# A change to a kernel

A Trainium2 kernel in Tile. Each change is traced through the code before it is run; then its result is given, and at the end why.

## The inputs

From the reference program:

~~~python
D_MODEL = 1024
BATCH = 1
SEQ = 1024
DEPTH = 1
A_HEADS = 4
A_HEAD_DIM = 64
A_WIDTH = A_HEADS * A_HEAD_DIM
IDX_HEADS = 4
IDX_DIM = 64
TOPK_MAX = 256
B_GROUPS = 4
B_WIDTH = 256
B_GROUP_DIM = B_WIDTH // B_GROUPS
CHUNK = 128
C_HEADS = 4
C_HEAD_DIM = 32
C_V_DIM = 2 * C_HEAD_DIM
C_WIDTH = C_HEADS * C_V_DIM
N_BRANCH = 3
D_FF = 4 * D_MODEL
Q_BLOCK = 128
EPS = 1e-6
NEG = -1e30
IN_SIZES = (
    A_WIDTH, A_WIDTH, A_WIDTH,
    IDX_HEADS * IDX_DIM, IDX_DIM, IDX_HEADS,
    2 * B_WIDTH,
    C_HEADS * 2 * C_HEAD_DIM,
    C_HEADS * 2 * C_HEAD_DIM,
    C_WIDTH,
    N_BRANCH * D_MODEL,
)
N_IN = sum(IN_SIZES)
kernel_name = "hybrid_dsa_gmlp_diffattn_gated"
_first_inputs = setup_inputs
_narrow_inputs = setup_inputs
~~~

The reference program's inputs, by name, type and shape:

~~~text
x: float32 [1, 1024, 1024]
attn_norm_g: float32 [1, 1024]
w_in: float32 [1, 1024, 5444]
idx_k_norm_g: float32 [1, 64]
idx_k_norm_b: float32 [1, 64]
sgu_norm_g: float32 [1, 256]
sgu_norm_b: float32 [1, 256]
sgu_w_s: float32 [1, 4, 128, 128]
sgu_b_s: float32 [1, 4, 128]
diff_lambda: float32 [1, 4, 32]
diff_subln_g: float32 [1, 64]
w_branch_a: float32 [1, 256, 1024]
w_branch_b: float32 [1, 256, 1024]
w_branch_c: float32 [1, 256, 1024]
w_out: float32 [1, 1024, 1024]
mlp_norm_g: float32 [1, 1024]
w_ff1: float32 [1, 1024, 4096]
w_ff2: float32 [1, 4096, 1024]
final_norm_g: float32 [1024]
~~~

## The kernel

This version passes the check below. Parts that the changes do not touch are left out, as marked.

~~~python
import math
from contextlib import ExitStack
import concourse.bass as bass
import concourse.tile as tile
from concourse import mybir
from concourse.masks import make_identity
# ... lines 7 to 12 stand in the diff
P = 128
S = 1024
D = 1024
NT = S // P
KC = D // P
# ... lines 18 to 25 left out
O_AQ, O_AK, O_AV, O_IQ, O_IK, O_B, O_CQ, O_CK, O_CV, O_G = (
    0, 256, 512, 768, 1024, 1092, 1604, 1860, 2116, 2372)
IKW = 68
def trunk_kernel(tc, x, attn_g, w_in, ikg, ikb, sgug, sgub, sguw, sgubs, dlam, dsub,
                 wba, wbb, wbc, w_out, mlp_g, w_ff1, w_ff2, fin_g, out):
    nc = tc.nc
    x, w_in, sguw, sgubs, dlam = x[0], w_in[0], sguw[0], sgubs[0], dlam[0]
    w_br = {"a": wba[0], "b": wbb[0], "c": wbc[0]}
    w_out, w_ff1, w_ff2, out = w_out[0], w_ff1[0], w_ff2[0], out[0]
    with ExitStack() as top:
        cst = top.enter_context(tc.tile_pool(name="cst", bufs=1, reuse_waits="tile"))
        bigctx = top.enter_context(ExitStack())
# ... lines 38 to 49 stand in the diff
            br, bh, bl = bufs
            shape = [P, kc, nb]
            sz = "%d" % (kc * nb)
            raw = pool.tile(shape, F32, name="wr", tag="wr" + sz, bufs=br)
            dma(raw, src[k0:k0 + kc * P, c0:c0 + nb].rearrange("(k p) n -> p k n", p=P))
            H = pool.tile(shape, F32R, name="wh", tag="wh" + sz, bufs=bh)
            L = pool.tile(shape, F32R, name="wl", tag="wl" + sz, bufs=bl)
            nc.scalar.copy(H, raw)
            nc.gpsimd.tensor_tensor(L, raw, hi(H), op=ALU.subtract)
            return H, L
        def mm(ps, pairs):
            n = len(pairs)
            for i, (st, mv) in enumerate(pairs):
                nc.tensor.matmul(ps, st, mv, start=(i == 0), stop=(i == n - 1))
        def split_pairs(chunks):
            pairs = []
# ... lines 66 to 72 stand in the diff
        nc.vector.memset(nhalf, -0.5)
        def rstd_of(ms, shape, name):
            r = small(shape, name)
            nc.gpsimd.tensor_tensor(r, ms, nhalf[:, 0:shape[1]], op=ALU.pow)
# ... lines 77 to 84 left out
        def to_T(hn, i, TH, TL, tpool):
            half, c = divmod(i, 4)
            for cg in range(2):
                tp = tpool.tile([P, 4, P], F32, name="tp", tag="tp")
                for k in range(4):
                    nc.tensor.transpose(tp[:, k, :], hn[:, (4 * cg + k) * P:(4 * cg + k + 1) * P], ident)
                dH = TH[half][:, 4 * cg:4 * cg + 4, c * P:(c + 1) * P]
                dL = TL[half][:, 4 * cg:4 * cg + 4, c * P:(c + 1) * P]
                nc.scalar.copy(dH, tp)
                nc.vector.tensor_tensor(dL, tp, hi(dH), op=ALU.subtract)
        def big_pair(name):
# ... lines 96 to 124 stand in the diff
                return load_slab(wp, w_in, 0, c0, 8, P, W1)
            xts = []
            g_bc = stk("g_bc", F32)
            for i in range(NT):
                xt = ebuf("xt") if i % 2 == 0 else ebuf("xt")
                dma(xt, x[i * P:(i + 1) * P, :])
# ... lines 131 to 177 stand in the diff
                nc.vector.bn_stats(st6, ikn[:, i, :])
                nc.vector.bn_aggr(mv[:, i, :], st6)
                store_v(ps, "c", i)
            cm = p1.tile([P, 2 * S], BF16, name="cm")
# ... lines 182 to 189 stand in the diff
            sb_bc = p1.tile([P, 256], F32, name="sb_bc")
            dma(sg_bc, sgug[0].partition_broadcast(P))
            dma(sb_bc, sgub[0].partition_broadcast(P))
            subg = p1.tile([P, 1], F32, name="subg")
# ... lines 194 to 202 stand in the diff
            for i in range(NT):
                nc.vector.tensor_scalar(ikn[:, i, :], ikn[:, i, :], mv[:, i, 0:1], ikrs[:, i:i + 1],
                                        op0=ALU.subtract, op1=ALU.mult)
            nc.vector.tensor_tensor(ikn, ikn, ikg_bc.unsqueeze(1).to_broadcast([P, NT, 64]), op=ALU.mult)
            nc.vector.tensor_tensor(ikn, ikn, ikb_bc.unsqueeze(1).to_broadcast([P, NT, 64]), op=ALU.add)
            KS1 = stk("iKH")
            KS2 = stk("iKL")
            for g in range(2):
                tp = pst.tile([P, 4, P], F32, name="tp", tag="tp")
# ... lines 212 to 218 left out
            def new_scr(name):
                return [[dram.tile([P, S], F32, name="%s%d%d" % (name, j, l)) for l in range(2)] for j in range(2)]
            def proj_T(c0, scr, lo0=0):
                for jt in range(2):
                    w_ = load_st(c0 + jt * P)
                    for half in range(2):
                        lo = lo0 if half == 0 else 0
# ... lines 226 to 233 stand in the diff
                        dma(scr[jt][0][:, cs], hi(H[:, 0:w]))
                        dma(scr[jt][1][:, cs], hi(L[:, 0:w]))
                        yield
# ... lines 237 to 247 left out
            def cmask(i, n):
                return cm[:, S - P * i:S - P * i + n]
            def index_head(h):
                j, r = divmod(h, 2)
                Q = stk("iQ")
                dma(hi(Q[0:64, 256:S]), iq_s[j][0][r * 64:(r + 1) * 64, 256:S])
# ... lines 254 to 267 stand in the diff
                index_head(h)
            pr = small([P, 2, 32], "lpr", 1)
            nc.vector.tensor_tensor(pr[:, 0, :], lq[:, 0, :], lq[:, 1, :], op=ALU.mult)
            nc.vector.tensor_tensor(pr[:, 1, :], lq[:, 2, :], lq[:, 3, :], op=ALU.mult)
# ... lines 272 to 277 left out
            M = {}
            NQ = len(QT)
            ON_ACT = (7, 4, 3)
            thr = p1.tile([P, NQ], F32, name="selthr")
            def to_float(K, tag):
                t = small([P, NQ], "selt", 2, I32)
                f = small([P, NQ], tag, 2, I32)
# ... lines 285 to 290 stand in the diff
                K = small([P, NQ], "selK", 1, I32)
                nc.vector.memset(K, INT_MIN)
                for b in range(31, -1, -1):
                    cand = small([P, NQ], "selc", 2, I32)
                    if b == 31:
                        nc.vector.memset(cand, 0)
                    else:
                        nc.vector.tensor_scalar(cand, K, 1 << b, None, op0=ALU.bitwise_or)
# ... lines 299 to 305 stand in the diff
                                                 accum_out=cnt[:, a:a + 1])
                        else:
                            nc.vector.tensor_scalar(junk[:, 0:P * (i + 1)], sc[i], th, None,
                                                    op0=ALU.is_lt, op1=ALU.add, accum_out=cnt[:, a:a + 1])
# ... lines 310 to 313 left out
                lo = small([P, NQ], "sello", 1, I32)
                hi_ = small([P, NQ], "selhi", 1, I32)
                K1 = small([P, NQ], "selK1", 1, I32)
# ... lines 317 to 323 left out
                nc.vector.tensor_scalar(hi_, hi_, 16, None, op0=ALU.logical_shift_left)
                nc.vector.tensor_tensor(K1, hi_, lo, op=ALU.bitwise_or)
                f1 = to_float(K1, "self")
                cnt = small([P, NQ], "selcnt", 2)
# ... lines 328 to 334 stand in the diff
                nc.vector.tensor_scalar(ge, cnt, float(TOPK), None, op0=ALU.is_ge)
# ... lines 336 to 356 stand in the diff
            def pv_pair(Pt, j, V, finish):
                O = pso.tile([P, 256], F32, name="O", tag="O")
                last = 2 * j + 1
                for m_ in range(j + 1):
                    blocks = [(kt, q) for kt in (2 * m_, 2 * m_ + 1) for q in range(2) if kt <= 2 * j + q]
                    w = len(blocks) * P
                    tp = pst.tile([P, 4, P], F32, name="tp", tag="tp")
                    order = sorted(range(len(blocks)), key=lambda b: -blocks[b][1])
                    def tr(b):
                        kt, q = blocks[b]
                        return nc.tensor.transpose(tp[:, b, :], Pt[q][:, kt * P:(kt + 1) * P], ident)
                    first = tr(order[0])
                    with tc.issue_after(first.ins):
# ... lines 370 to 377 stand in the diff
                        a = 0 if kt == 2 * m_ else 256
                        q0 = P if kt == last else 0
# ... lines 380 to 399 stand in the diff
                for h in range(4):
                    Qs, Ks = [], []
                    for sub in range(2):
                        hs = 2 * h + sub
                        j, r = divmod(hs, 4)
                        Q, Kk = stk("cQ"), stk("cK")
# ... lines 406 to 412 left out
                    for j in range(4):
                        Pt, r1s = [], []
                        for q in range(2):
                            i = 2 * j + q
# ... lines 417 to 428 stand in the diff
                            cc = small([P, 1], "ccc")
                            nc.vector.reciprocal(r1, s1)
                            nc.vector.reciprocal(r2, s2_)
                            nc.vector.scalar_tensor_tensor(cc, s1, neglam, r2, op0=ALU.mult, op1=ALU.mult)
                            nc.vector.scalar_tensor_tensor(E1[:, 0:n], E2[:, 0:n], cc, E1[:, 0:n],
                                                           op0=ALU.mult, op1=ALU.add)
                            Pt.append(E1)
                            r1s.append(r1)
# ... lines 437 to 461 stand in the diff
                                                axis=mybir.AxisListType.X, op=ALU.add)
                        ms = small([P, 4], "oms")
# ... lines 464 to 510 stand in the diff
                    ve = small([P, 1], "veb")
                    nc.vector.bn_stats(st6, gv)
# ... lines 513 to 515 left out
                    nc.vector.tensor_scalar(gv, gv, mv_[:, 0:1], r, op0=ALU.subtract, op1=ALU.mult)
                    nc.gpsimd.tensor_tensor(gv, gv, sg_bc, op=ALU.mult)
# ... lines 518 to 529 stand in the diff
                        ps = mmps()
# ... lines 531 to 585 stand in the diff
                    rs = slice(r * 64, r * 64 + 64)
                    Q, K1, K2 = stk("aQ"), stk("aK1"), stk("aK2")
                    dma(hi(Q[0:64, :]), aq_s[jq][0][rs, :])
# ... lines 589 to 593 left out
                    dma(hi(V), vscr["a"][h].rearrange("p k e -> p (k e)"))
                    for j in range(4):
                        Pt = []
# ... lines 597 to 626 stand in the diff
                        return False
                return True
            def run_all(g):
                while next(g, 0) is None:
                    pass
            sel = selection()
# ... lines 633 to 639 stand in the diff
                more = next(ca, 0) is None
                next(sel, 0)
                next(fill, 0)
                k += 1
# ... lines 644 to 679 stand in the diff
                return psm.tile([P, 512], F32, name="mm2", tag="mm2")
            x3 = [p2.tile([P, D], F32, name="x3_%d" % i) for i in range(NT)]
            h2 = [p2.tile([P, 8, 512], F32R, name="h2H%d" % i) for i in range(2)]
# ... lines 683 to 687 left out
            def wo_pairs(i, slab, k0):
                half, c = divmod(i, 4)
                cs = slice(c * P, (c + 1) * P)
# ... lines 691 to 717 left out
            fp = ph.enter_context(tc.tile_pool(name="fp", bufs=1, reuse_waits="tile", side="right"))
            FG = 4
            NG = D_FF // (FG * P)
            WF = (3, 5, 5)
# ... lines 722 to 760 left out
def kernel(**inputs):
# ... lines 762 to 768 left out
    for name in _INS:
        a = _np.ascontiguousarray(inputs[name])
        arrays[f"in_{name}_dram"] = a
        args.append(nc.dram_tensor(f"in_{name}_dram", a.shape, _mybir.dt.from_np(a.dtype), kind="ExternalInput").ap())
# ... lines 773 to 779 stand in the diff
~~~

## The check

Each version is built for the chip and then run in the instruction-level simulator with its race detector on. The run must end, and the outputs must be finite and agree with the reference within bounds. A version can fail by a data race, a semaphore race, a deadlock, NaN or inf, wrong values, a read of memory that it has not written, or a refusal by the build. The simulator fills memory that was never written with NaN and refuses most reads of bytes that still belong to an earlier tile. Tile gives a tile its slot at its first write; tiles of one tag take their slots in the order in which the code first writes them, while other ready work may be reordered; a deadlock over slots is found when the kernel is built.

## Change 1, to the kernel above

~~~diff
--- before.py
+++ after.py
@@ -7,6 +7,7 @@
 F32 = mybir.dt.float32
 F32R = mybir.dt.float32r
 BF16 = mybir.dt.bfloat16
+F16 = mybir.dt.float16
 I32 = mybir.dt.int32
 AF = mybir.ActivationFunctionType
 ALU = mybir.AluOpType
@@ -38,12 +39,12 @@
         big = bigctx.enter_context(tc.tile_pool(name="big", bufs=4, reuse_waits="tile", side="right"))
         wpctx = bigctx.enter_context(ExitStack())
         wp = wpctx.enter_context(tc.tile_pool(name="wp", bufs=1, reuse_waits="tile", side="right"))
-        sm = top.enter_context(tc.tile_pool(name="sm", bufs=1, reuse_waits="tile"))
         dram = top.enter_context(tc.tile_pool(name="dram", bufs=1, space=bass.MemoryType.DRAM))
         def dma(dst, src):
             nc.sync.dma_start(dst, src)
+        spool = [None]
         def small(shape, name, bufs=4, dtype=F32):
-            return sm.tile(shape, dtype, name=name, tag=name, bufs=bufs)
+            return spool[0].tile(shape, dtype, name=name, tag=name, bufs=bufs)
         def hi(t):
             return t.bitcast(F32)
         def load_slab(pool, src, k0, c0, kc, nb, bufs):
@@ -66,7 +67,7 @@
             for sh, sl, mh, ml in chunks:
                 pairs += [(sh, mh), (sh, ml), (sl, mh)]
             return pairs
-        W1 = (2, 2, 2)
+        W1 = (2, 3, 3)
         ident = cst.tile([P, P], F32, name="ident")
         make_identity(nc, ident)
         nhalf = cst.tile([P, 8], F32, name="nhalf")
@@ -96,29 +97,42 @@
             Hs = [big.tile([P, 8, 512], F32R, name=name + "H", tag="big") for _ in range(2)]
             Ls = [big.tile([P, 8, 512], F32R, name=name + "L", tag="big") for _ in range(2)]
             return Hs, Ls
-        m_b = [dram.tile([P, S], F32, name="m_b%d" % j) for j in range(8)]
-        t_g = {z: [dram.tile([P, S], F32, name="t_%s%d" % (z, j)) for j in range(8)] for z in "ac"}
+        t_g = {z: [dram.tile([P, S], F32, name="t_%s%d" % (z, j)) for j in range(8)] for z in "abc"}
+        y_s = {z: [[dram.tile([P, S], F32, name="y_%s%d%d" % (z, l, c)) for c in range(2)] for l in range(2)]
+               for z in "abc"}
         hH, hL = big_pair("h")
         with ExitStack() as ph:
             p1 = ph.enter_context(tc.tile_pool(name="p1", bufs=1, reuse_waits="tile"))
+            spool[0] = p1
             psm = ph.enter_context(tc.tile_pool(name="psm", bufs=3, space=bass.MemoryType.PSUM))
-            pss = ph.enter_context(tc.tile_pool(name="pss", bufs=1, space=bass.MemoryType.PSUM))
+            pss = ph.enter_context(tc.tile_pool(name="pss", bufs=2, space=bass.MemoryType.PSUM))
             pst = ph.enter_context(tc.tile_pool(name="pst", bufs=2, space=bass.MemoryType.PSUM))
             pso = ph.enter_context(tc.tile_pool(name="pso", bufs=1, space=bass.MemoryType.PSUM))
             def stk(name, dtype=F32R):
                 return p1.tile([P, S], dtype, name=name, tag="stk", bufs=6)
-            NE = 3
+            NE = 4
             def ebuf(name, dtype=F32):
                 return p1.tile([P, S], dtype, name=name, tag="E", bufs=NE)
-            def s2(name, shape=(P, 512), dtype=F32):
-                return p1.tile(list(shape), dtype, name=name, tag="s2", bufs=8)
+            def eu(name, dtype=F32):
+                return p1.tile([P, 1088], dtype, name=name, tag="Eu", bufs=2)
+            def ring(tag, bufs, n, dt=F32):
+                def f(name, shape=(P, n), dtype=dt):
+                    return p1.tile(list(shape), dtype, name=name, tag=tag, bufs=bufs)
+                return f
+            st2 = ring("st", 4, 512)
+            g1 = ring("g", 4, 256)
+            pt = ring("pt", 4, 512, F32R)
+            oa = ring("oa", 7, 256)
+            sja = ring("sja", 1, S, BF16)
+            sjd = ring("sjd", 1, S, BF16)
+            sjp = ring("sjp", 1, S, F16)
             YW = 2176
             def ybuf(name, dtype=F32R):
-                return p1.tile([P, YW], dtype, name=name, tag="y", bufs=4)
-            def yT_tiles(name):
-                return [ybuf(name + s)[:, 0:2 * S].rearrange("p (c n) -> p c n", c=2) for s in ("H", "L")]
+                return p1.tile([P, YW], dtype, name=name, tag="y", bufs=2)
             def mmps():
                 return psm.tile([P, 512], F32, name="mm", tag="mm")
+            def spsum():
+                return pss.tile([P, 512], F32, name="S", tag="S")
             def load_cols(c0):
                 return [load_slab(wp, w_in, 512 * i, c0, 4, 256, W1) for i in range(2)]
             def load_st(c0):
@@ -131,47 +145,54 @@
                 xts.append(xt)
                 if i == 0:
                     dma(g_bc, attn_g[0].partition_broadcast(P))
-                    cvk = []
+                    cv_parts = []
+                    for alloc, k0, kn in ((ybuf, 0, 6), (eu, 6, 2)):
+                        pair = [alloc(nm, F32R)[:, 0:kn * 324].rearrange("p (k n) -> p k n", k=kn)
+                                for nm in ("cvH", "cvL")]
+                        cv_parts.append((k0, kn, pair))
                     for s in range(2):
-                        raw = wp.tile([P, 4, 256], F32, name="wr", tag="wr1024", bufs=2)
+                        raw = wp.tile([P, 4, 256], F32, name="wr", tag="wr1024", bufs=W1[0])
                         dma(raw, w_in[512 * s:512 * s + 512, O_CV:O_CV + 256].rearrange("(k p) n -> p k n", p=P))
-                        raw2 = s2("rik", (P, 4, IKW))
+                        raw2 = st2("rik", (P, 4, IKW))
                         dma(raw2, w_in[512 * s:512 * s + 512, O_IK:O_IK + IKW].rearrange("(k p) n -> p k n", p=P))
-                        H = ybuf("cvH")[:, 0:1296].rearrange("p (k n) -> p k n", k=4)
-                        L = ybuf("cvL")[:, 0:1296].rearrange("p (k n) -> p k n", k=4)
-                        for src, lo, hi_ in ((raw, 0, 256), (raw2, 256, 324)):
-                            nc.scalar.copy(H[:, :, lo:hi_], src)
-                            nc.gpsimd.tensor_tensor(L[:, :, lo:hi_], src, hi(H[:, :, lo:hi_]), op=ALU.subtract)
-                        cvk.append((H, L))
+                        for k0, kn, (H, L) in cv_parts:
+                            a, b = max(k0, 4 * s), min(k0 + kn, 4 * s + 4)
+                            if a >= b:
+                                continue
+                            for src, lo, hi_ in ((raw, 0, 256), (raw2, 256, 324)):
+                                sv = src[:, a - 4 * s:b - 4 * s, :]
+                                dH, dL = H[:, a - k0:b - k0, lo:hi_], L[:, a - k0:b - k0, lo:hi_]
+                                nc.scalar.copy(dH, sv)
+                                nc.gpsimd.tensor_tensor(dL, sv, hi(dH), op=ALU.subtract)
+                    cvk = {k: (H[:, k - k0, :], L[:, k - k0, :]) for k0, kn, (H, L) in cv_parts
+                           for k in range(k0, k0 + kn)}
                 junk = stk("junk", F32)
                 rms_apply(xt, g_bc, xt, junk)
                 to_T(xt, i, hH, hL, pst)
-            def tok_chunks(i, slabs, n0=0, n1=256):
+            def cols(slabs):
+                return {k: (slabs[k // 4][0][:, k % 4, :], slabs[k // 4][1][:, k % 4, :]) for k in range(KC)}
+            def tok_chunks(i, ws):
                 half, c = divmod(i, 4)
-                ch = []
-                for k in range(KC):
-                    H, L = slabs[k // 4]
-                    ch.append((hH[half][:, k, c * P:(c + 1) * P], hL[half][:, k, c * P:(c + 1) * P],
-                               H[:, k % 4, n0:n1], L[:, k % 4, n0:n1]))
-                return ch
+                cs = slice(c * P, (c + 1) * P)
+                return [(hH[half][:, k, cs], hL[half][:, k, cs]) + ws[k] for k in range(KC)]
             def tr_chunks(half, w, lo=0):
                 H, L = w
                 return [(H[:, k, :], L[:, k, :], hH[half][:, k, lo:512], hL[half][:, k, lo:512])
                         for k in range(KC)]
             vscr = {"c": dram.tile([4, P, 8, P], F32, name="cvs"), "a": dram.tile([4, P, 8, P], F32, name="avs")}
             def store_v(ps, key, i):
-                vt = s2("vt", (P, 4, 2, 64), F32R)
+                vt = st2("vt", (P, 4, 2, 64), F32R)
                 pv = ps[:, 0:256].rearrange("p (h e) -> p h e", h=4)
                 nc.scalar.copy(vt[:, :, 0, :], pv)
                 nc.vector.tensor_tensor(vt[:, :, 1, :], pv, hi(vt[:, :, 0, :]), op=ALU.subtract)
                 dma(vscr[key].rearrange("h p k e -> p h k e")[:, :, i, :],
                     hi(vt).rearrange("p h l e -> p h (l e)"))
-            ikn = s2("ikn", (P, NT, 64))
+            ikn = sja("ikn", (P, NT, 64), F32)
             wh_sc = p1.tile([P, NT, 4], F32, name="wh_sc")
             mv = p1.tile([P, NT, 2], F32, name="ikmv")
             for i in range(NT):
                 ps = mmps()
-                mm(ps[:, 0:324], split_pairs(tok_chunks(i, cvk, 0, 324)))
+                mm(ps[:, 0:324], split_pairs(tok_chunks(i, cvk)))
                 nc.vector.tensor_copy(ikn[:, i, :], ps[:, 256:320])
                 nc.vector.tensor_copy(wh_sc[:, i, :], ps[:, 320:324])
                 st6 = small([P, 6], "st6")
@@ -182,8 +203,8 @@
             nc.gpsimd.memset(cm, 0.0)
             nc.gpsimd.affine_select(out=cm, in_=cm, compare_op=ALU.is_ge, fill=NEG, base=S,
                                     pattern=[[-1, 2 * S]], channel_multiplier=1)
-            ikg_bc = p1.tile([P, 64], F32, name="ikg_bc")
-            ikb_bc = p1.tile([P, 64], F32, name="ikb_bc")
+            early = sjd("early", (P, 512), F32)
+            ikg_bc, ikb_bc = early[:, 0:64], early[:, 64:128]
             dma(ikg_bc, ikg[0].partition_broadcast(P))
             dma(ikb_bc, ikb[0].partition_broadcast(P))
             sg_bc = p1.tile([P, 256], F32, name="sg_bc")
@@ -194,9 +215,24 @@
             dma(subg[0:64, :], dsub[0].unsqueeze(1))
             dma(subg[64:128, :], dsub[0].unsqueeze(1))
             nc.vector.tensor_scalar(subg, subg, 1.0 - LAM_INIT, None, op0=ALU.mult)
-            lq = p1.tile([P, 4, 32], F32, name="lq")
-            dma(lq.rearrange("p a b -> p (a b)"), dlam.rearrange("a b -> (a b)").partition_broadcast(P))
+            lq = early[:, 128:256].rearrange("p (a b) -> p a b", a=4)
+            dma(early[:, 128:256], dlam.rearrange("a b -> (a b)").partition_broadcast(P))
             neglam = p1.tile([P, 1], F32, name="neglam")
+            wl = st2("wsl", (P, 4, P))
+            dma(wl, sguw.rearrange("g t s -> t g s"))
+            nc.gpsimd.affine_select(out=wl, in_=wl, compare_op=ALU.is_ge, fill=0.0, base=0,
+                                    pattern=[[0, 4], [-1, P]], channel_multiplier=1)
+            wT = p1.tile([P, 4, P], F32, name="wsT")
+            tp = pst.tile([P, 4, P], F32, name="tp", tag="tp")
+            for g in range(4):
+                nc.tensor.transpose(tp[:, g, :], wl[:, g, :], ident)
+            nc.scalar.copy(wT, tp)
+            bsl = small([4, P], "bsl", 1)
+            dma(bsl, sgubs)
+            bsT = p1.tile([P, 4], F32, name="bsT")
+            tp = pst.tile([P, 4, P], F32, name="tp", tag="tp")
+            nc.tensor.transpose(tp[:, 0, 0:4], bsl, ident[0:4, 0:4])
+            nc.scalar.copy(bsT, tp[:, 0, 0:4])
             ikr = small([P, NT], "ikr", 1)
             nc.vector.tensor_scalar(ikr, mv[:, :, 1], EPS, None, op0=ALU.add)
             ikrs = rstd_of(ikr, [P, NT], "ikrs")
@@ -226,8 +262,8 @@
                         w = 512 - lo
                         ps = mmps()
                         mm(ps[:, 0:w], split_pairs(tr_chunks(half, w_, lo)))
-                        H = s2("stH", (P, 512), F32R)
-                        L = s2("stL", (P, 512), F32R)
+                        H = st2("stH", (P, 512), F32R)
+                        L = st2("stL", (P, 512), F32R)
                         nc.scalar.copy(H[:, 0:w], ps[:, 0:w])
                         nc.vector.tensor_tensor(L[:, 0:w], ps[:, 0:w], hi(H[:, 0:w]), op=ALU.subtract)
                         cs = slice(half * 512 + lo, half * 512 + 512)
@@ -254,14 +290,13 @@
                 dma(hi(Q[64:128, 256:S]), iq_s[j][1][r * 64:(r + 1) * 64, 256:S])
                 for i in QT:
                     n = P * (i + 1)
-                    ps = pss.tile([P, S], F32, name="S", tag="S")
+                    r_ = ebuf("ir")
                     for a in range(0, n, 512):
                         b = min(n, a + 512)
-                        nc.tensor.matmul(ps[:, a:b], Q[:, i * P:(i + 1) * P], KS1[:, a:b], start=True, stop=False)
-                        nc.tensor.matmul(ps[:, a:b], Q[0:64, i * P:(i + 1) * P], KS2[0:64, a:b],
-                                         start=False, stop=True)
-                    r_ = ebuf("ir")
-                    nc.scalar.activation(r_[:, 0:n], ps[:, 0:n], AF.Relu, scale=0.0625)
+                        ps = spsum()[:, 0:b - a]
+                        nc.tensor.matmul(ps, Q[:, i * P:(i + 1) * P], KS1[:, a:b], start=True, stop=False)
+                        nc.tensor.matmul(ps, Q[0:64, i * P:(i + 1) * P], KS2[0:64, a:b], start=False, stop=True)
+                        nc.scalar.activation(r_[:, a:b], ps, AF.Relu, scale=0.0625)
                     nc.vector.scalar_tensor_tensor(sc[i], r_[:, 0:n], wh_sc[:, i, h:h + 1],
                                                    cmask(i, n) if h == 0 else sc[i], op0=ALU.mult, op1=ALU.add)
             for h in range(4):
@@ -285,6 +320,8 @@
                 nc.vector.tensor_scalar(t, K, 31, INT_MAX, op0=ALU.arith_shift_right, op1=ALU.bitwise_and)
                 nc.vector.tensor_tensor(f, K, t, op=ALU.bitwise_xor)
                 return f
+            def sjunk(i):
+                return (sja if i in ON_ACT else sjd)("junk")
             def selection():
                 for a, i in enumerate(QT):
                     nc.vector.memset(thr[:, a:a + 1], float(P * (i + 1) - TOPK * (2 if i in ON_ACT else 1)))
@@ -299,7 +336,7 @@
                     f = to_float(cand, "self")
                     cnt = small([P, NQ], "selcnt", 2)
                     for a, i in enumerate(QT):
-                        junk = s2("selj", (P, S), BF16)
+                        junk = sjunk(i)
                         th = f[:, a:a + 1].bitcast(F32)
                         if i in ON_ACT:
                             nc.scalar.activation(junk[:, 0:P * (i + 1)], sc[i], AF.Sign, bias=th, scale=-1.0,
@@ -328,7 +365,7 @@
                 nc.vector.memset(cnt, 0.0)
                 for a, i in enumerate(QT):
                     if i in ON_ACT:
-                        junk = s2("selj", (P, S), BF16)
+                        junk = sjunk(None)
                         nc.vector.tensor_scalar(junk[:, 0:P * (i + 1)], sc[i], f1[:, a:a + 1].bitcast(F32), None,
                                                 op0=ALU.is_ge, op1=ALU.add, accum_out=cnt[:, a:a + 1])
                 ge = small([P, NQ], "selge", 2, I32)
@@ -336,21 +373,25 @@
                 nc.vector.copy_predicated(K, ge, K1)
                 yield
                 tau = to_float(K, "tau")
+                ms_ = [eu("M%d" % k) for k in range(2)]
+                mplace = {6: (ms_[0], 0), 5: (ms_[0], 896), 3: (ms_[0], 1664),
+                          7: (ms_[1], 0), 4: (ms_[1], 1024), 2: (ms_[1], 1664)}
                 for a, i in enumerate(QT):
                     n = P * (i + 1)
                     th = tau[:, a:a + 1].bitcast(F32)
-                    gt = s2("selj", (P, S), BF16)[:, 0:n]
-                    eq = s2("seleq", (P, S), BF16)[:, 0:n]
+                    gt = sja("selgt")[:, 0:n]
+                    eq = sjd("seleq")[:, 0:n]
                     cg = small([P, 1], "selcg", 2)
                     need = small([P, 1], "selneed", 2)
                     nc.vector.tensor_scalar(gt, sc[i], th, None, op0=ALU.is_gt, op1=ALU.add, accum_out=cg)
                     nc.vector.tensor_scalar(eq, sc[i], th, None, op0=ALU.is_equal)
                     nc.vector.tensor_scalar(need, cg, -1.0, float(TOPK), op0=ALU.mult, op1=ALU.add)
-                    pf = ebuf("pf")[:, 0:n]
+                    pf = sjp("pf")[:, 0:n]
                     nc.vector.tensor_tensor_scan(pf, eq, cm[:, 0:n], 0.0, op0=ALU.add, op1=ALU.add)
                     nc.vector.scalar_tensor_tensor(eq, pf, need, eq, op0=ALU.is_le, op1=ALU.mult)
                     nc.vector.tensor_tensor(gt, gt, eq, op=ALU.add)
-                    m = p1.tile([P, n], BF16, name="M%d" % i)
+                    t_, o_ = mplace[i]
+                    m = t_.bitcast(BF16)[:, o_:o_ + n]
                     nc.vector.tensor_scalar(m, gt, -1.0, -NEG, op0=ALU.add, op1=ALU.mult)
                     M[i] = m
                     yield
@@ -370,8 +411,8 @@
                         for b in order[1:]:
                             tr(b)
                     tpf = tp.rearrange("p k n -> p (k n)")
-                    H = s2("ptH", (P, 512), F32R)
-                    L = s2("ptL", (P, 512), F32R)
+                    H = pt("ptH")
+                    L = pt("ptL")
                     nc.scalar.copy(H[:, 0:w], tpf[:, 0:w])
                     nc.vector.tensor_tensor(L[:, 0:w], tpf[:, 0:w], hi(H[:, 0:w]), op=ALU.subtract)
                     for kt in (2 * m_, 2 * m_ + 1):
@@ -380,20 +421,25 @@
                         for part, T in enumerate((H, L)):
                             nc.tensor.matmul(O[:, q0:256], V[:, kt * P:(kt + 1) * P], T[:, a:a + 256 - q0],
                                              start=(kt == 0 and part == 0), stop=(kt == last and part == 1))
-                lo = s2("olo", (64, 256))
+                lo = oa("olo", (64, 256))
                 nc.scalar.copy(lo, O[64:128, :])
                 finish(O, lo)
-            def softmax_tile(ps, n, mask, scale, name):
+            def softmax_tile(logits, n, mask, scale, name):
                 E = ebuf(name)
-                m = small([P, 1], name + "m", 6)
-                nc.vector.tensor_tensor_reduce(out=E[:, 0:n], in0=ps[:, 0:n], in1=mask, op0=ALU.add, op1=ALU.min,
-                                               scale=-scale, scalar=3e38, accum_out=m)
+                m = None
+                for a in range(0, n, 512):
+                    b = min(n, a + 512)
+                    mp = small([P, 1], name + "m", 6)
+                    nc.vector.tensor_tensor_reduce(out=E[:, a:b], in0=logits(a, b), in1=mask[:, a:b], op0=ALU.add,
+                                                   op1=ALU.min, scale=-scale, scalar=3e38, accum_out=mp)
+                    if m is not None:
+                        nc.vector.tensor_tensor(mp, mp, m, op=ALU.min)
+                    m = mp
                 s_ = small([P, 1], name + "s", 6)
                 nc.scalar.activation(E[:, 0:n], E[:, 0:n], AF.Exp, bias=m, scale=-1.0, accum_out=s_)
                 return E, s_
             cq_s, ck_s = new_scr("cq"), new_scr("ck")
             aq_s, ak_s = new_scr("aq"), new_scr("ak")
-            state = {}
             def c_attention():
                 o_s = [dram.tile([P, 4, 256], F32, name="o_s%d" % g) for g in range(2)]
                 scale = 32.0 ** -0.5
@@ -417,12 +463,12 @@
                             n = P * (i + 1)
                             es = []
                             for sub in range(2):
-                                ps = pss.tile([P, S], F32, name="S", tag="S")
-                                for a in range(0, n, 512):
-                                    b = min(n, a + 512)
-                                    nc.tensor.matmul(ps[:, a:b], Qs[sub][:, i * P:(i + 1) * P], Ks[sub][:, a:b],
+                                def logits(a, b, sub=sub, i=i):
+                                    ps = spsum()[:, 0:b - a]
+                                    nc.tensor.matmul(ps, Qs[sub][:, i * P:(i + 1) * P], Ks[sub][:, a:b],
                                                      start=True, stop=True)
-                                es.append(softmax_tile(ps, n, cmask(i, n), scale, "cE"))
+                                    return ps
+                                es.append(softmax_tile(logits, n, cmask(i, n), scale, "cE"))
                             (E1, s1), (E2, s2_) = es
                             r1 = small([P, 1], "cr1", 6)
                             r2 = small([P, 1], "cr2")
@@ -437,25 +483,23 @@
                             if q == 0:
                                 yield
                         def finish(O, lo, j=j, h=h, r1s=r1s):
-                            oT = s2("oT", (64, 256))
+                            oT = oa("oT", (64, 256))
                             nc.vector.tensor_tensor(oT, O[0:64, :], lo, op=ALU.add)
                             tp = pst.tile([P, 4, P], F32, name="tp", tag="tp")
                             for q in range(2):
                                 nc.tensor.transpose(tp[:, q, 0:64], oT[:, q * P:(q + 1) * P], ident[0:64, 0:64])
-                            ot = s2("ot", (P, 2, 64))
+                            ot = oa("ot", (P, 2, 64))
                             for q in range(2):
                                 nc.scalar.activation(ot[:, q, :], tp[:, q, 0:64], AF.Copy, scale=r1s[q])
                             dma(o_s[j // 2][:, 2 * (j % 2):2 * (j % 2) + 2, h * 64:(h + 1) * 64], ot)
                         pv_pair(Pt, j, V, finish)
                         yield
-                yc = yT_tiles("yc")
-                state["c"] = yc
                 for g in range(2):
                     tps = [pst.tile([P, 4, P], F32, name="tp", tag="tp") for _ in range(2)]
                     og = ebuf("og").rearrange("p (i c) -> p i c", i=4)
                     dma(og, o_s[g])
                     for k in range(4):
-                        sq = s2("osq", (P, 256))
+                        sq = oa("osq")
                         ss = small([P, 4], "oss")
                         nc.vector.tensor_tensor(sq, og[:, k, :], og[:, k, :], op=ALU.mult)
                         nc.vector.tensor_reduce(ss, sq.rearrange("p (h e) -> p h e", h=4),
@@ -464,47 +508,33 @@
                         nc.vector.tensor_scalar(ms, ss, 1.0 / 64, EPS, op0=ALU.mult, op1=ALU.add)
                         r = rstd_of(ms, [P, 4], "orstd")
                         ov = og[:, k, :].rearrange("p (h e) -> p h e", h=4)
-                        on = s2("on", (P, 4, 64))
+                        on = oa("on", (P, 4, 64))
                         nc.vector.tensor_tensor(on, ov, r.unsqueeze(2).to_broadcast([P, 4, 64]), op=ALU.mult)
                         onf = on.rearrange("p h e -> p (h e)")
                         for c in range(2):
                             nc.tensor.transpose(tps[c][:, k, :], onf[:, c * P:(c + 1) * P], ident)
                     for c in range(2):
                         tpf = tps[c].rearrange("p k n -> p (k n)")
-                        dH = yc[0][:, c, g * 512:(g + 1) * 512]
-                        dL = yc[1][:, c, g * 512:(g + 1) * 512]
+                        dH, dL = pt("ycH"), pt("ycL")
                         nc.scalar.activation(dH, tpf, AF.Copy, scale=subg)
                         nc.vector.scalar_tensor_tensor(dL, tpf, subg, hi(dH), op0=ALU.mult, op1=ALU.subtract)
+                        for l, d_ in enumerate((dH, dL)):
+                            dma(y_s["c"][l][c][:, g * 512:(g + 1) * 512], hi(d_))
                     yield
             def sgu():
-                wl = s2("wsl", (P, 4, P))
-                dma(wl, sguw.rearrange("g t s -> t g s"))
-                nc.gpsimd.affine_select(out=wl, in_=wl, compare_op=ALU.is_ge, fill=0.0, base=0,
-                                        pattern=[[0, 4], [-1, P]], channel_multiplier=1)
-                wT = s2("wsT", (P, 4, P))
-                tp = pst.tile([P, 4, P], F32, name="tp", tag="tp")
-                for g in range(4):
-                    nc.tensor.transpose(tp[:, g, :], wl[:, g, :], ident)
-                nc.scalar.copy(wT, tp)
-                bsl = small([4, P], "bsl", 1)
-                dma(bsl, sgubs)
-                bsT = p1.tile([P, 4], F32, name="bsT")
-                tp = pst.tile([P, 4, P], F32, name="tp", tag="tp")
-                nc.tensor.transpose(tp[:, 0, 0:4], bsl, ident[0:4, 0:4])
-                nc.scalar.copy(bsT, tp[:, 0, 0:4])
                 def gelu2(ps, dst):
-                    sq = s2("gsq", (P, 256))
+                    sq = g1("gsq")
                     nc.scalar.activation(sq, ps, AF.Square)
                     nc.vector.tensor_scalar(sq, sq, 0.044715, 1.0, op0=ALU.mult, op1=ALU.add)
                     nc.vector.tensor_tensor(sq, sq, ps, op=ALU.mult)
                     nc.scalar.activation(sq, sq, AF.Tanh, scale=GELU_C)
                     nc.vector.scalar_tensor_tensor(dst, sq, 1.0, ps, op0=ALU.add, op1=ALU.mult)
-                vs = load_cols(O_B + 256)
+                vs = cols(load_cols(O_B + 256))
                 vn_s = [dram.tile([P, 4, 256], F32, name="vn_s%d" % g) for g in range(2)]
                 for i in range(NT):
                     ps = mmps()
                     mm(ps[:, 0:256], split_pairs(tok_chunks(i, vs)))
-                    gv = s2("gv", (P, 256))
+                    gv = g1("gv")
                     gelu2(ps[:, 0:256], gv)
                     st6 = small([P, 6], "st6")
                     mv_ = small([P, 2], "mvb")
@@ -518,12 +548,10 @@
                     nc.gpsimd.tensor_tensor(gv, gv, sb_bc, op=ALU.add)
                     dma(vn_s[i // 4][:, i % 4, :], gv)
                     yield
-                us = load_cols(O_B)
-                yb = yT_tiles("yb")
-                state["b"] = yb
+                us = cols(load_cols(O_B))
                 for g2 in range(2):
-                    u = p1.tile([P, S], F32, name="u", tag="Eu", bufs=2).rearrange("p (i c) -> p i c", i=4)
-                    vn = p1.tile([P, S], F32, name="vn", tag="Eu", bufs=2).rearrange("p (i c) -> p i c", i=4)
+                    u = eu("u")[:, 0:S].rearrange("p (i c) -> p i c", i=4)
+                    vn = eu("vn")[:, 0:S].rearrange("p (i c) -> p i c", i=4)
                     dma(vn, vn_s[g2])
                     for k in range(4):
                         i = 4 * g2 + k
@@ -531,55 +559,41 @@
                         mm(ps[:, 0:256], split_pairs(tok_chunks(i, us)))
                         gelu2(ps[:, 0:256], u[:, k, :])
                         yield
+                    yield
                     for g in range(4):
-                        pv = pso.tile([P, 256], F32, name="O", tag="O").rearrange("p (i e) -> p i e", i=4)
-                        nc.tensor.matmul(pv, wT[:, g, :], vn[:, :, g * 64:(g + 1) * 64],
-                                         start=True, stop=True)
+                        pv = mmps()[:, 0:256].rearrange("p (i e) -> p i e", i=4)
+                        nc.tensor.matmul(pv, wT[:, g, :], vn[:, :, g * 64:(g + 1) * 64], start=True, stop=True)
                         uv = u[:, :, g * 64:(g + 1) * 64]
                         nc.vector.scalar_tensor_tensor(uv, pv, bsT[:, g:g + 1], uv, op0=ALU.add, op1=ALU.mult)
+                    yield
                     for c in range(2):
-                        for k2 in range(2):
-                            tp = pso.tile([P, 256], F32, name="O", tag="O")
-                            for k in range(2):
-                                nc.tensor.transpose(tp[:, k * P:(k + 1) * P],
-                                                    u[:, 2 * k2 + k, c * P:(c + 1) * P], ident)
-                            t0 = g2 * 512 + k2 * 256
-                            dH = yb[0][:, c, t0:t0 + 256]
-                            dL = yb[1][:, c, t0:t0 + 256]
-                            nc.scalar.activation(dH, tp, AF.Copy, scale=0.5)
-                            nc.vector.scalar_tensor_tensor(dL, tp, 0.5, hi(dH), op0=ALU.mult, op1=ALU.subtract)
+                        tp = mmps()
+                        for k in range(4):
+                            nc.tensor.transpose(tp[:, k * P:(k + 1) * P], u[:, k, c * P:(c + 1) * P], ident)
+                        yt = [st2("yt", (P, 512), F32R) for _ in range(2)]
+                        nc.scalar.activation(yt[0], tp, AF.Copy, scale=0.5)
+                        nc.vector.scalar_tensor_tensor(yt[1], tp, 0.5, hi(yt[0]), op0=ALU.mult, op1=ALU.subtract)
+                        for l in range(2):
+                            dma(y_s["b"][l][c][:, g2 * 512:(g2 + 1) * 512], hi(yt[l]))
                     yield
             def proj_v(c0, key):
-                slabs = load_cols(c0)
+                slabs = cols(load_cols(c0))
                 for i in range(NT):
                     ps = mmps()
                     mm(ps[:, 0:256], split_pairs(tok_chunks(i, slabs)))
                     store_v(ps, key, i)
                     yield
-            def br_pairs(w, z, half):
-                hs = slice(half * 512, half * 512 + 512)
-                (bH, bL), (yH, yL) = w, state[z]
-                return split_pairs([(bH[:, k, :], bL[:, k, :], yH[:, k, hs], yL[:, k, hs]) for k in range(2)])
-            def load_br(z, j):
-                return load_slab(wp, w_br[z], 0, j * P, 2, P, (1, 2, 2))
             def gates(z, zi):
                 for j in range(8):
                     w_ = load_st(O_G + zi * D + j * P)
-                    bw = load_br(z, j) if z == "b" else None
                     for half in range(2):
                         ps = mmps()
                         mm(ps, split_pairs(tr_chunks(half, w_)))
-                        t = s2("gt")
+                        t = st2("gt")
                         nc.scalar.activation(t, ps, AF.Tanh, scale=0.5)
-                        if z == "b":
-                            pb = mmps()
-                            mm(pb, br_pairs(bw, z, half))
-                            nc.vector.scalar_tensor_tensor(t, t, 1.0, pb, op0=ALU.add, op1=ALU.mult)
-                        dma((m_b if z == "b" else t_g[z])[j][:, half * 512:half * 512 + 512], t)
+                        dma(t_g[z][j][:, half * 512:half * 512 + 512], t)
                         yield
             def a_attention():
-                ya = yT_tiles("ya")
-                state["a"] = ya
                 scale = 64.0 ** -0.5
                 for h in range(4):
                     jq, r = divmod(h, 2)
@@ -597,30 +611,43 @@
                         for q in range(2):
                             i = 2 * j + q
                             n = P * (i + 1)
-                            ps = pss.tile([P, S], F32, name="S", tag="S")
-                            for a in range(0, n, 512):
-                                b = min(n, a + 512)
-                                nc.tensor.matmul(ps[:, a:b], Q[:, i * P:(i + 1) * P], K1[:, a:b],
-                                                 start=True, stop=False)
-                                nc.tensor.matmul(ps[:, a:b], Q[0:64, i * P:(i + 1) * P], K2[0:64, a:b],
+                            def logits(a, b, i=i):
+                                ps = spsum()[:, 0:b - a]
+                                nc.tensor.matmul(ps, Q[:, i * P:(i + 1) * P], K1[:, a:b], start=True, stop=False)
+                                nc.tensor.matmul(ps, Q[0:64, i * P:(i + 1) * P], K2[0:64, a:b],
                                                  start=False, stop=True)
-                            E, s_ = softmax_tile(ps, n, M[i] if i in M else cmask(i, n), scale, "aE")
+                                return ps
+                            E, s_ = softmax_tile(logits, n, M[i] if i in M else cmask(i, n), scale, "aE")
                             rr = small([P, 1], "arr")
                             nc.vector.reciprocal(rr, s_)
                             nc.gpsimd.tensor_scalar(E[:, 0:n], E[:, 0:n], rr, 1.0, op0=ALU.mult, op1=ALU.mult)
                             Pt.append(E)
                         def finish(O, lo, j=j, rs=rs, jq=jq):
-                            yf = s2("yf", (P, 256))
-                            nc.vector.tensor_tensor(yf[rs, :], O[0:64, :], lo, op=ALU.add)
-                            dH = ya[0][rs, jq, j * 256:(j + 1) * 256]
-                            dL = ya[1][rs, jq, j * 256:(j + 1) * 256]
-                            nc.scalar.copy(dH, yf[rs, :])
-                            nc.vector.tensor_tensor(dL, yf[rs, :], hi(dH), op=ALU.subtract)
+                            yf = oa("yf", (64, 256))
+                            yt = [oa("yt", (64, 256), F32R) for _ in range(2)]
+                            nc.vector.tensor_tensor(yf, O[0:64, :], lo, op=ALU.add)
+                            nc.scalar.copy(yt[0], yf)
+                            nc.vector.tensor_tensor(yt[1], yf, hi(yt[0]), op=ALU.subtract)
+                            for l in range(2):
+                                dma(y_s["a"][l][jq][rs, j * 256:(j + 1) * 256], hi(yt[l]))
                         pv_pair(Pt, j, V, finish)
                         yield
             def chain(*gens):
                 for g in gens:
                     yield from g
+            done = set()
+            def mark(name):
+                done.add(name)
+                return
+                yield
+            def zipped(*gens):
+                gens = list(gens)
+                while gens:
+                    for g in list(gens):
+                        if next(g, 0) == 0:
+                            gens.remove(g)
+                        else:
+                            yield
             def step(g, n=1):
                 for _ in range(n):
                     if next(g, 0) == 0:
@@ -633,7 +660,8 @@
             for g in (proj_T(O_CQ, cq_s), proj_T(O_CK, ck_s)):
                 for _ in g:
                     step(sel)
-            fill = chain(proj_T(O_AQ, aq_s), proj_T(O_AK, ak_s), proj_v(O_AV, "a"), sgu(), gates("b", 1))
+            fill = chain(zipped(sgu(), chain(proj_T(O_AQ, aq_s), proj_T(O_AK, ak_s), gates("c", 2))),
+                         proj_v(O_AV, "a"), mark("av"), gates("b", 1), gates("a", 0))
             ca = c_attention()
             more, k = True, 0
             while more:
@@ -644,36 +672,56 @@
                 if k % 2:
                     next(fill, 0)
             run_all(sel)
-            run_all(fill)
-            fill = chain(gates("c", 2), gates("a", 0))
+            while "av" not in done:
+                next(fill)
             aa = a_attention()
             while next(aa, 0) is None:
                 next(fill, 0)
                 next(fill, 0)
             run_all(fill)
+            yT = {}
+            for z in "bca":
+                if z == "b":
+                    b2 = [ybuf("ybH"), ybuf("ybL")]
+                    tiles = [[t[:, c * S:(c + 1) * S] for c in range(2)] for t in b2]
+                elif z == "c":
+                    tiles = [[stk("ycT") for c in range(2)] for l in range(2)]
+                else:
+                    tiles = [[stk("yaT") for c in range(2)], [ebuf("yaT", F32R) for c in range(2)]]
+                for l in range(2):
+                    for c in range(2):
+                        dma(hi(tiles[l][c]), y_s[z][l][c])
+                yT[z] = tiles
             mH, mL = big_pair("m")
             for j in range(8):
-                wa, wc = load_br("a", j), load_br("c", j)
-                ta, t_c, mb = stk("ta", F32), stk("tc", F32), stk("mb", F32)
-                dma(ta, t_g["a"][j])
-                dma(t_c, t_g["c"][j])
-                dma(mb, m_b[j])
+                bw = {}
+                for z in "bca":
+                    raw, bH, bL = g1("wr", (P, 2, P)), oa("wh", (P, 2, P), F32R), oa("wl", (P, 2, P), F32R)
+                    dma(raw, w_br[z][:, j * P:(j + 1) * P].rearrange("(k p) n -> p k n", p=P))
+                    nc.scalar.copy(bH, raw)
+                    nc.gpsimd.tensor_tensor(bL, raw, hi(bH), op=ALU.subtract)
+                    bw[z] = bH, bL
                 for half in range(2):
                     hs = slice(half * 512, half * 512 + 512)
-                    pc, pa = mmps(), mmps()
-                    mm(pc, br_pairs(wc, "c", half))
-                    mm(pa, br_pairs(wa, "a", half))
-                    c_, a_ = t_c[:, hs], ta[:, hs]
-                    nc.vector.scalar_tensor_tensor(c_, c_, 1.0, pc, op0=ALU.add, op1=ALU.mult)
-                    nc.gpsimd.tensor_tensor(c_, c_, mb[:, hs], op=ALU.add)
-                    nc.vector.scalar_tensor_tensor(a_, a_, 1.0, pa, op0=ALU.add, op1=ALU.mult)
-                    nc.gpsimd.tensor_tensor(a_, a_, c_, op=ALU.add)
+                    acc = None
+                    for z in "bca":
+                        (bH, bL), (yH, yL) = bw[z], yT[z]
+                        t = (st2("tg") if z != "c" else pt("tg", dtype=F32))
+                        dma(t, t_g[z][j][:, hs])
+                        ps = mmps()
+                        mm(ps, split_pairs([(bH[:, k, :], bL[:, k, :], yH[k][:, hs], yL[k][:, hs])
+                                            for k in range(2)]))
+                        nc.vector.scalar_tensor_tensor(t, t, 1.0, ps, op0=ALU.add, op1=ALU.mult)
+                        if acc is not None:
+                            nc.gpsimd.tensor_tensor(t, t, acc, op=ALU.add)
+                        acc = t
                     dH = mH[half][:, j, :]
-                    nc.scalar.activation(dH, a_, AF.Copy, scale=0.5)
-                    nc.vector.scalar_tensor_tensor(mL[half][:, j, :], a_, 0.5, hi(dH),
+                    nc.scalar.activation(dH, acc, AF.Copy, scale=0.5)
+                    nc.vector.scalar_tensor_tensor(mL[half][:, j, :], acc, 0.5, hi(dH),
                                                    op0=ALU.mult, op1=ALU.subtract)
         with ExitStack() as ph:
             p2 = ph.enter_context(tc.tile_pool(name="p2", bufs=1, reuse_waits="tile"))
+            spool[0] = p2
             psm = ph.enter_context(tc.tile_pool(name="psm2", bufs=6, space=bass.MemoryType.PSUM))
             pst = ph.enter_context(tc.tile_pool(name="pst2", bufs=2, space=bass.MemoryType.PSUM))
             def mmps():
@@ -773,7 +821,7 @@
     for i, (shape, dtype) in enumerate(_OUTS):
         dt = _mybir.dt.from_np(_np.dtype(dtype))
         args.append(nc.dram_tensor(f"out_{i}_dram", shape, dt, kind="ExternalOutput").ap())
-    with _tile.TileContext(nc) as tc:
+    with _tile.TileContext(nc, schedule_with_timeline_sim=True) as tc:
         trunk_kernel(tc, *args)
     r = _run(nc, [arrays], core_ids=[0])
     return r.results[0]["out_0_dram"]
~~~

### Trace

1. Hunks in order.
- `F16` added; pool `sm` removed, `small` draws from `spool[0]` (`p1`, later `p2`).
- `W1` (2,3,3).
- DRAM `t_g["b"]`, `y_s`; `pss` becomes 2 × [P,512]; `E` 4 slots; tag `s2` split into `st`, `g`, `pt`, `oa`, `sja`, `sjd`; `sjp` for `pf`, before in `E`; `y` 2 slots; `eu`.
- cv weights go into `ybuf` (k 0–5) and `eu` (k 6–7).
- `ikn` moves into `sja`; `early` in `sjd` holds `ikg_bc`, `ikb_bc`, `lq`; `wT`, `bsT` setup moves early.
- Logits are formed per 512 columns via `spsum`; selection junk goes to `sja`/`sjd`/`sjp`; masks `M` go into two `eu` tiles.
- y results go through `y_s`; `sgu` uses `mmps`; `fill` is reordered with `zipped` and `mark`; the merge is rewritten; `schedule_with_timeline_sim=True`.

2. Space. PSUM: `psm` 3 + `pss` 2 + `pst` 2 + `pso` 1 = 8 banks, fits. SBUF change per partition in bytes:
- Old rings: `s2` 16384, `y` 34816, `E` 12288, `Eu` 8192, `M` 33·128·2 = 8448, `ikg/ikb/lq` 1024; total 81152.
- New: `st` 8192, `g` 4096, `pt` 8192, `oa` 7168, `sj*` 6144, `y` 17408, `E` 16384, `Eu` 8704, `wT` 2048; total 78336.
- `wp`: `wh1024`, `wl1024` gain 4096 each; `load_br` tags (5 × 1024) go; net +3072.
- Growth is about 256 bytes plus padding. The full total cannot be formed, since some allocations are left out.

3. cv weights. 6·324 = 1944 ≤ 2176 and 2·324 = 648 ≤ 1088. s=0: the `ybuf` part takes a,b = 0,4 and the `eu` part is skipped (6 ≥ 4). s=1: `ybuf` takes 4,6 from `src[:,0:2]` into `H[:,4:6]`; `eu` takes 6,8 from `src[:,2:4]` into `H[:,0:2]`. All eight chunks are written before the `mm(ps[:, 0:324], ...)` loop, after which both `Eu` slots come free.

4. `early` and `ikn`. The last readers of `early` are the `ikn` scaling and the `pr` products, all written before `selection` is first stepped. `ikn` is scaled just before the `KS1`/`KS2` transpose loop, whose body is left out. Each tile is 2048 bytes, the size of the bf16 junk that follows it in the single slot. No printed reader follows a junk write.

5. Is `load_cols` now held across other loads of the same tag? `load_cols` slabs are [P,4,256] and `load_st` slabs [P,8,128]; `sz` = 1024 for both, so they share `wh1024` and `wl1024`, 3 slots each. In `zipped`, the first `sgu` step writes `vs` (2 slots), read until `sgu` step 8. `proj_T(O_AQ)` takes the third slot; its next `load_st` waits for that slab's two half matmuls, which come earlier in the code. At step 9 `us` takes the two slots of `vs`, whose readers are all earlier. With 3 slots the ring resolves, a tile taking whichever slot is free at its first write.

6. Who holds `Eu` (2 slots) when the masks arrive? `ms_ = [eu("M%d" % k) ...]` is first written in the tail of `selection`, and `M[i]` is read only in `a_attention`, after `"av"`. `sgu` takes `u` and `vn` twice (g2 = 0, 1) from the same tag. Every `sgu` allocation must come before the first mask write in code order, or the tag needs more than 2 live tiles.

`sgu` steps: 1–8 the `vs` tiles; g2=0 runs 9–15 (four k steps, the bare `yield`, mixing, transposes); g2=1 writes `vn` and `u` at step 16 and ends at 22. `zipped` alternates with the second chain (4+4+16 = 24 steps), so `sgu` step n is `fill` step 2n−1: step 16 is `fill` 31, step 22 is `fill` 43.

7. Main loop rate. Each trip does one `next(sel)`, one `next(fill)`, and one more when k is odd after the increment. After trip T, `fill` has run T + ⌈T/2⌉ steps: T=20 gives 30, T=21 gives 32. So the g2=1 tiles are first written in trip 21, and `fill` 43 falls in trip 29.

`sel` before the loop: 8 steps from the two `proj_T` calls. `QT` is tiles 2..7, matching `mplace`. The bit loop has 32 trips; its `yield` line is left out, as are lines 633–643 beyond those printed. At one yield per bit, steps 1–32 are bits, 33 the correction, 34 the first mask. Step 34 is trip 26 (8+26), after trip 21. `c_attention` gives 4·4·2 + 2 = 34 yields, so the loop lasts that long.

8. With those counts the first-write order on `Eu` is cv pair, `vn0`, `u0`, `vn1`, `u1`, then the masks. In the order 2,3,4 the masks touch `ms_[1]` first (i=2), then `ms_[0]`. The i=2 write in trip 26 waits on VectorE for `u1` or `vn1`. Their last readers are `sgu` step 21 (`fill` 41, trip 27, for `vn1`) and step 22 (trip 29), written later in the code. Do those readers depend on the mask? They need `mmps`, `st2`, `wT`, `bsT`. The waiting selection tail holds `gt`, `eq`, `pf` in `sja`, `sjd`, `sjp`, tags nothing else uses by then. Ready work may be reordered, so the `sgu` steps go first and no cycle forms. The new separate rings close this.

9. Mask layout in bf16 (2176 elements). `ms_[0]`: 0–896 (i=6), 896–1664 (i=5), 1664–2176 (i=3, n=512). `ms_[1]`: 0–1024, 1024–1664, 1664–2048. All disjoint and in range. `pf` in fp16 counts at most 1024; integers up to 2048 are exact, provided `cm[:, 0:n]` is 0. Its fill starts where S + p − col < 0, i.e. col > 1024, so it is.

10. Softmax. n=640: chunk 0–512 gives `mp`, chunk 512–640 a second one, combined by `min`; 2 of 6 slots. `E` with 4 slots: q=0 holds E1, E2; E2 is released; q=1 adds two, at most 4. `pv_pair` `oa` use: `lo`, `oT`, `ot`, or `lo`, `yf`, 2×`yt`, within 7. In the `a` finish, `yf` and `lo` both start at partition 0, with one PSUM input.

11. `sgu` transposes fill one [P,512] bank with four disjoint blocks, nothing accumulates. `gv` plus `sq` use 2 of 4 `g` slots.

12. `y_s` coverage. c: g=0,1 × c × l, full. b: g2=0,1, full. a: h gives (jq, rs) for all four quarters, j covers 4·256 columns. `t_g["b"]` is written by `gates("b", 1)` before `run_all(fill)` ends. `mark` adds `"av"` when `chain` reaches it, so the `while` ends.

13. Merge. `stk`: 4 + 2 = 6 of 6 slots; `ebuf` 2 of 4; `y` 2 of 2. `oa`: 6 live per j of 7; at j+1, `bH` takes the spare and `bL` waits for the j matmuls, which are earlier. `st`: `t` for b and a, `acc` chained b→c→a. `mH`/`mL` wait for `hH`/`hL`, last read by `gates("a", 0)`. The sum 0.5·Σ(tanh+1)·branch equals the old form; GpSimd touches SBUF only.

14. No certain fault appears. The riskiest new access is the mask write into `Eu`, closed by the order in steps 7–8, which rests on the unprinted yield count of `selection`; enough fewer yields would put a mask before `u1` and deadlock the build. SBUF space ranks second. A pass is the forecast.

Verdict before the run: it passes the check (chance of passing: 62 in 100).

### Result

The version passed the check.

## Why change 1 passed

A near version produced NaN or inf:

~~~text
NonfiniteError: avs_347 has 16384 nan elements, 12.5%
~~~

From that version to this one:

~~~diff
--- before.py
+++ after.py
@@ -636,4 +636,9 @@
                 for g in gens:
                     yield from g
+            done = set()
+            def mark(name):
+                done.add(name)
+                return
+                yield
             def zipped(*gens):
                 gens = list(gens)
@@ -657,5 +662,5 @@
                     step(sel)
             fill = chain(zipped(sgu(), chain(proj_T(O_AQ, aq_s), proj_T(O_AK, ak_s), gates("c", 2))),
-                         proj_v(O_AV, "a"), gates("b", 1), gates("a", 0))
+                         proj_v(O_AV, "a"), mark("av"), gates("b", 1), gates("a", 0))
             ca = c_attention()
             more, k = True, 0
@@ -668,4 +673,6 @@
                     next(fill, 0)
             run_all(sel)
+            while "av" not in done:
+                next(fill)
             aa = a_attention()
             while next(aa, 0) is None:
~~~

The easiest place to break was the DRAM scratch `vscr["a"]` (`avs`). The change moved `proj_v(O_AV, "a")` behind the zipped group in `fill` and removed the `run_all(fill)` that used to drain it before `a_attention`. The rule comes from the code and the builder: Tile draws a dependency from accesses already traced, so a read traced before its write gets no wait; here the simulator reported the never-written slice of `avs` as NaN.

`store_v(ps, key, i)` writes one of 8 slices, `[:, :, i, :]`, per step. `a_attention` reads all 8 at once with `dma(hi(V), vscr["a"][h].rearrange("p k e -> p (k e)"))`. The loop `while "av" not in done: next(fill)` keeps this right: `mark("av")` runs only after `proj_v` is exhausted.

Without it, the count of `fill` steps decides. The zipped group takes 22 + 24 = 46 steps and `proj_v` takes steps 47 to 54, while 34 yields of `c_attention` give 35 trips and 35 + 18 = 53 steps in the loop, all of whose lines are printed. One slice is left. One head's view holds 128·8·128 = 131072 elements; the message's 16384 is 12.5% of it, one slice, likely i = 7 of head 0. A run on the chip was not made.

The trace in hindsight. No step decided the real risk. Step 12 touched the guard ("so the `while` ends") but checked only termination, never that it places the eighth `store_v` before the read of `vscr["a"]`. Step 7 is wrong in one remark: none of lines 633 to 643 is left out, since 633 to 639 stand in the diff and 640 to 643 in the listing; its counts are not affected. Step 14 ranked the mask write into `Eu` first; the pass settles that no slot cycle forms there and that SBUF fits. Steps 7 and 8 rested on the left-out yield count of `selection` and on taking `QT` as tiles 2..7; step 4 rested on the left-out transpose body.

To carry over. When a change reorders interleaved generators or drops a `run_all`, list each DRAM scratch that one generator writes and another reads, and count steps to confirm that the last write is traced before the first read.
